# A change to a kernel

A Trainium2 kernel in Tile. Each change is traced through the code before it is run; then its result is given, and at the end why.

## The inputs

From the reference program:

~~~python
D_MODEL = 1024
BATCH = 1
SEQ = 256
DEPTH = 2
N_A_LAYERS = DEPTH // 2
N_B_LAYERS = DEPTH - N_A_LAYERS
HEAD_DIM = 64
Q_BLOCK = 128
LN_EPS = 1e-5
NEG_INF = -1e30
TINY = 1e-30
F32 = jnp.float32
A_WINDOWS = (128, 512, 2048)
A_DILATIONS = (1, 4, 16)
A_N_GROUPS = len(A_WINDOWS)
A_HEADS = D_MODEL // HEAD_DIM
A_WIDTH = A_HEADS * HEAD_DIM
A_IN_COLS = A_N_GROUPS * 3 * A_WIDTH
B_HEADS = D_MODEL // HEAD_DIM
B_KV_GROUPS = 4
B_HPG = B_HEADS // B_KV_GROUPS
B_WIDTH = B_HEADS * HEAD_DIM
B_N_BRANCH = 3
B_Q_COLS = B_WIDTH + B_N_BRANCH * B_HEADS
B_KV_COLS = 2 * B_N_BRANCH * B_KV_GROUPS * HEAD_DIM
CMP_LEN = 32
CMP_STRIDE = 16
CMP_HIDDEN = 256
SLC_BLOCK = 64
N_SELECT = 16
WIN = 512
FORCE_SCORE = 1e4
N_EXPERT_GROUPS = 4
EXPERTS_PER_GROUP = 4
N_EXPERTS = N_EXPERT_GROUPS * EXPERTS_PER_GROUP
TOP_K_EXPERTS = 2
D_EXPERT = 256
MOE_CHUNK = 2048
DEEPNORM_ALPHA = (2.0 * DEPTH) ** 0.25
DEEPNORM_BETA = (8.0 * DEPTH) ** -0.25
~~~

The reference program's inputs, by name, type and shape:

~~~text
x: float32 [1, 256, 1024]
a_w_in: float32 [1, 1024, 9216]
a_w_out: float32 [1, 1024, 1024]
b_w_kv: float32 [1024, 1536]
b_cmp_pos: float32 [2, 32, 64]
b_cmp_w1: float32 [2, 2048, 256]
b_cmp_b1: float32 [2, 256]
b_cmp_w2: float32 [2, 256, 64]
b_cmp_b2: float32 [2, 64]
b_w_q: float32 [1, 1024, 1072]
b_b_q: float32 [1, 1072]
b_w_out: float32 [1, 1024, 1024]
moe_w_router: float32 [2, 1024, 20]
moe_b_router: float32 [2, 20]
moe_w_gate_up: float32 [2, 16, 1024, 512]
moe_w_down: float32 [2, 16, 256, 1024]
ln_mix_g: float32 [2, 1024]
ln_mix_b: float32 [2, 1024]
ln_ffn_g: float32 [2, 1024]
ln_ffn_b: float32 [2, 1024]
~~~

## The kernel

This version passes the check below.

~~~python
import numpy as np
import concourse.bass as bass
import concourse.tile as tile
from concourse import mybir
from contextlib import ExitStack
F32 = mybir.dt.float32
F32R = mybir.dt.float32r
BF16 = mybir.dt.bfloat16
I32 = mybir.dt.int32
U32 = mybir.dt.uint32
AH1, AH2, AH3, AH4 = 7, 12, 4, 8
PL = 0
AF = mybir.ActivationFunctionType
ALU = mybir.AluOpType
AX = mybir.AxisListType
PSUM = bass.MemoryType.PSUM
P = 128
T = 256
D = 1024
NH = 16
HD = 64
NE = 16
CAP = 64
ALPHA = float((2.0 * 2) ** 0.25)
EPS = 1e-5
NEG = -1e30
TINY = 1e-30
SLOPE = [float(np.float32(2.0 ** (-8.0 * (h + 1) / 16))) for h in range(NH)]
PERM = np.array([4 * k + a for a in range(4) for k in range(64)])
def _pack(parts):
    off, cols, n = {}, [], 0
    for k, v in parts.items():
        v = np.asarray(v, np.float32)
        off[k] = (n, n + v.shape[1])
        n += v.shape[1]
        cols.append(v)
    return np.ascontiguousarray(np.concatenate(cols, 1)), off
def _constants():
    pr = np.arange(P)
    t = PERM
    c = {}
    c["ident"] = np.eye(P)
    c["tri"] = np.triu(np.ones((P, P)), 1)
    qs = np.zeros((P, 8))
    for pp in range(8):
        qs[:64, pp] = 0.125 / SLOPE[2 * pp]
        qs[64:, pp] = 0.125 / SLOPE[2 * pp + 1]
    c["qs"] = qs
    c["iota"] = np.broadcast_to(np.arange(1, CAP + 1), (P, CAP))
    c["wdesc"] = np.broadcast_to(np.arange(4, 0, -1), (P, 4))
    c["io16"] = np.broadcast_to(np.arange(16), (P, 16))
    c["eps"] = np.full((P, 1), EPS)
    c["hmask"] = pr[:, None] // 32 == np.arange(4)[None, :]
    rv = np.zeros((P, 2))
    bc = np.full((P, 2, 16), NEG)
    for tc in range(2):
        dd = (tc * P + pr)[:, None] - (np.arange(16) * 16 + 31)[None, :]
        bc[:, tc] = np.where((dd >= 0) & (np.arange(16)[None, :] < 15), -dd, NEG)
        rv[:, tc] = (tc * P + pr) >= 31
    c["rowv"] = rv
    c["bcmp"] = bc.reshape(P, 32)
    sel = np.zeros((P, 20))
    for k in range(4):
        for e in range(20):
            sel[32 * k + e, e] = 1
    c["lsel"] = sel
    ad = np.full((P, 2, 512), NEG)
    for qc in range(2):
        tq = t[qc * P : (qc + 1) * P][:, None]
        d0 = tq - t[None, :]
        ad[:, qc, 0:256] = np.where((d0 >= 0) & (d0 <= 128), -d0, NEG)
        d1 = tq - t[qc * P : (qc + 1) * P][None, :]
        ad[:, qc, 256:384] = np.where((d1 >= 0) & (d1 % 4 == 0), -d1, NEG)
        ad[:, qc, 384:512] = np.where((d1 >= 0) & (d1 % 16 == 0), -d1, NEG)
    d0 = pr[:, None] - pr[None, :]
    near = np.where(d0 >= 0, -d0, NEG)
    far = -(d0 + 128)
    return _pack(c), ad.reshape(P, 1024).astype(np.float32), np.concatenate([near, far, near], 1).astype(np.float32)
(CONST, COFF), ADIST, BDIST = _constants()
NCONST = CONST.shape[1]
NU = 16
NB = 32 + 256 + 256 + 384 + 64 + 1 + 9 + 384
def trunk(tc, A, out, stop=None, dbg=None):
    nc = tc.nc
    V = nc.vector
    S = nc.scalar
    with ExitStack() as ctx:
        cpool = ctx.enter_context(tc.tile_pool(name="cpool", bufs=1))
        up = ctx.enter_context(tc.tile_pool(name="up", bufs=NU))
        hlp = ctx.enter_context(tc.tile_pool(name="hlp", bufs=4))
        pp = ctx.enter_context(tc.tile_pool(name="pp", bufs=4))
        ptp = ctx.enter_context(tc.tile_pool(name="ptp", bufs=5))
        kp = ctx.enter_context(tc.tile_pool(name="kp", bufs=5))
        sm = ctx.enter_context(tc.tile_pool(name="sm", bufs=3))
        mp = ctx.enter_context(tc.tile_pool(name="mp", bufs=2))
        def U(shape, name, dt=F32):
            return up.tile(shape, dt, tag="u", name=name)
        def HL(shape, name, dt=F32R):
            return hlp.tile(shape, dt, tag="hl", name=name)
        psum = {t: ctx.enter_context(tc.tile_pool(name="ps" + t, bufs=n, space=PSUM)) for t, n in (("A", 2), ("Y", 1), ("R", 1), ("S", 2), ("T", 1), ("O", 1))}
        rot, turn = {}, {}
        def banks(**uses):
            for k, v in uses.items():
                rot[k] = v
                turn[k] = 0
        def B(use, shape, name):
            tag = rot[use][turn[use] % len(rot[use])]
            turn[use] += 1
            return psum[tag].tile(shape, F32, tag=tag, name=name)
        def cst(key):
            a, b = COFF[key]
            return cs[:, a:b]
        def mm(out, l, r, start, stop):
            nc.tensor.matmul(out, l, r, start=start, stop=stop)
        def mm3(out, lH, lL, rH, rL, first, last):
            mm(out, lH, rH, first, False)
            mm(out, lH, rL, False, False)
            mm(out, lL, rH, False, last)
        def splitT(dstH, dstL, src):
            S.copy(dstH, src)
            V.tensor_tensor(dstL, src, dstH.bitcast(F32), op=ALU.subtract)
        stream = []
        for i in range(4):
            for b in range(9):
                stream.append((A["a_win"][i, b], "u"))
        for i in range(4):
            stream.append((A["a_wout"][i], "u"))
        def experts(layer):
            for p in range(8):
                for e in (2 * p, 2 * p + 1):
                    stream.append((A["gu"][layer, e, 0], "u"))
                    stream.append((A["gu"][layer, e, 1], "u"))
                    stream.append((A["dn"][layer, e], "hl"))
        experts(0)
        for b in (0, 1):
            stream.append((A["wkv"][b], "u"))
        for b in range(2):
            for hf in range(2):
                stream.append((A["w1"][b, hf], "u"))
        for b in (2, 3, 4, 5):
            stream.append((A["wkv"][b], "u"))
        for g in range(4):
            stream.append((A["wq"][g], "u"))
        for i in range(4):
            stream.append((A["b_wout"][i], "u"))
        experts(1)
        st = {"next": 0, "loaded": [], "ahead": 5, "cap": 10**9}
        def load_to(n):
            while len(st["loaded"]) < min(n, len(stream)):
                src, kind = stream[len(st["loaded"])]
                pieces = 4 if len(st["loaded"]) == 0 else 1
                t = U([P, 2048], "w") if kind == "u" else HL([P, 2048], "wd", F32)
                for q in range(pieces):
                    s = slice(q * 2048 // pieces, (q + 1) * 2048 // pieces)
                    nc.sync.dma_start(t[:, s], src[:, s])
                st["loaded"].append(t)
        def take():
            i = st["next"]
            st["next"] += 1
            load_to(min(i + 1 + st["ahead"], max(i + 1, st["cap"])))
            t = st["loaded"][i]
            st["loaded"][i] = None
            return t
        def split(w, pieces=1, pool=0):
            h = HL([P, 2048], "wh")
            l = HL([P, 2048], "wl")
            for q in range(pieces):
                s = slice(q * 2048 // pieces, (q + 1) * 2048 // pieces)
                S.copy(h[:, s], w[:, s])
                if pool:
                    a = slice(0, 2048 - pool)
                    b = slice(2048 - pool, 2048)
                    nc.gpsimd.tensor_tensor(l[:, b], w[:, b], h[:, b].bitcast(F32), op=ALU.subtract)
                    V.tensor_tensor(l[:, a], w[:, a], h[:, a].bitcast(F32), op=ALU.subtract)
                else:
                    V.tensor_tensor(l[:, s], w[:, s], h[:, s].bitcast(F32), op=ALU.subtract)
            return h, l
        cs = cpool.tile([P, NCONST], F32, name="cs")
        x = U([P, 2, D], "x")
        S.dma_start(cs[:, 0:P], A["cst"][:, 0:P])
        nc.sync.dma_start(x[:, 0], A["x"][0])
        nc.sync.dma_start(x[:, 1], A["x"][1])
        load_to(1)
        S.dma_start(cs[:, P:], A["cst"][:, P:])
        ident = cst("ident")
        adist_t = U([P, 1024], "adist")
        load_to(3)
        S.dma_start(adist_t, A["adist"])
        banks(A="AAYR", S="S", T="T", O="O")
        aH = U([P, 8, T], "xTH", F32R)
        aL = U([P, 8, T], "xTL", F32R)
        for c in range(2):
            for g in range(2):
                ps = B("A", [P, 4, P], "xps")
                for k in range(4):
                    kc = 4 * g + k
                    nc.tensor.transpose(ps[:, k], x[:, c, kc * P : (kc + 1) * P], ident)
                splitT(aH[:, 4 * g : 4 * g + 4, c * P : (c + 1) * P], aL[:, 4 * g : 4 * g + 4, c * P : (c + 1) * P], ps)
        def projT(w, aH, aL):
            ps = B("A", [P, 2, T], "psT_")
            wh, wl = [t.rearrange("p (k c) -> p k c", k=8) for t in w]
            for j in range(2):
                s = slice(j * P, (j + 1) * P)
                for k in range(8):
                    mm3(ps[:, j], wh[:, k, s], wl[:, k, s], aH[:, k], aL[:, k], k == 0, k == 7)
            return ps
        def projN(w, aH, aL):
            ps = B("A", [P, 2, T], "psN_")
            wh, wl = [t.rearrange("p (k c) -> p k c", k=8) for t in w]
            for j in range(2):
                s = slice(j * P, (j + 1) * P)
                for k in range(8):
                    mm3(ps[:, j], aH[:, k, s], aL[:, k, s], wh[:, k], wl[:, k], k == 0, k == 7)
            return ps
        def a_proj(i):
            q = U([P, 3, 2, T], "q")
            k = U([P, 3, 2, T], "k")
            v = U([P, 3, 2, T], "v")
            for g in range(3):
                for s in range(3):
                    w = split(take(), pieces=4 if i == g == s == 0 else 1)
                    if s == 0:
                        ps = projT(w, aH, aL)
                        for j in range(2):
                            S.activation(q[:, g, j], ps[:, j], AF.Copy, scale=cst("qs")[:, 2 * i + j : 2 * i + j + 1])
                    elif s == 1:
                        ps = projT(w, aH, aL)
                        V.tensor_copy(k[:, g], ps)
                    else:
                        ps = projN(w, aH, aL)
                        S.copy(v[:, g], ps)
            return q, k, v
        adist = adist_t.rearrange("p (c n) -> p c n", c=2)
        def a_attn(i, qkv, oH, oL, qc):
            q, k, v = qkv
            qs = slice(qc * P, (qc + 1) * P)
            po = B("O", [P, 2, P], "po")
            for pr in range(2):
                p = pp.tile([P, 2, 512], F32, tag="p", name="p")
                sc = [B("S", [P, 512], "sc") for hh in range(2)]
                for g, (c0, c1, ks) in enumerate(((0, 256, slice(0, 256)), (256, 384, qs), (384, 512, qs))):
                    for hh in range(2):
                        r = slice(64 * hh, 64 * hh + 64)
                        mm(sc[hh][:, c0:c1], q[r, g, pr, qs], k[r, g, pr, ks], True, True)
                for hh in range(2):
                    h = 4 * i + 2 * pr + hh
                    nm = sm.tile([P, 1], F32, tag="nm", name="nm")
                    l = sm.tile([P, 1], F32, tag="l", name="l")
                    V.tensor_tensor_reduce(out=p[:, hh], in0=sc[hh], in1=adist[:, qc], scale=-SLOPE[h], scalar=3e38, op0=ALU.add, op1=ALU.min, accum_out=nm)
                    S.activation(p[:, hh], p[:, hh], AF.Exp, bias=nm, scale=-1.0, accum_out=l)
                    V.reciprocal(l, l)
                    V.tensor_scalar(p[:, hh], p[:, hh], l, None, op0=ALU.mult)
                for hh in range(2):
                    pt = B("T", [P, 4, P], "pt")
                    for b in range(4):
                        nc.tensor.transpose(pt[:, b], p[:, hh, b * P : (b + 1) * P], ident)
                    pT = ptp.tile([P, 4, P], F32, tag="pT", name="pT")
                    if hh == 0:
                        S.copy(pT, pt)
                    else:
                        V.tensor_copy(pT, pt)
                    cols = slice(128 * pr + 64 * hh, 128 * pr + 64 * hh + 64)
                    for b, (g, kc) in enumerate(((0, 0), (0, 1), (1, qc), (2, qc))):
                        mm(po[64 * hh : 64 * hh + 64, pr], v[:, g, kc, cols], pT[:, b], b == 0, b == 3)
            splitT(oH[:, 2 * i : 2 * i + 2, qs], oL[:, 2 * i : 2 * i + 2, qs], po)
        def dump(ap):
            nc.sync.dma_start(dbg, ap)
        class OutProj:
            def __init__(self, tags):
                self.bank = [[B(t, [P, 512], "mix") for n in range(2)] for t in tags]
                self.w = {}
            def part(self, i, cs, keep=False):
                wh, wl = self.w.pop(i) if i in self.w else split(take())
                if keep:
                    self.w[i] = (wh, wl)
                for c in cs:
                    s = slice(c * P, (c + 1) * P)
                    for k2 in range(2):
                        k = 2 * i + k2
                        for n in range(2):
                            o = k2 * D + n * 512
                            mm3(self.bank[c][n], oH[:, k, s], oL[:, k, s], wh[:, o : o + 512], wl[:, o : o + 512], k == 0, k == 7)
            def add(self, c, h):
                for n in range(2):
                    s = slice(n * 512, (n + 1) * 512)
                    V.scalar_tensor_tensor(h[:, c, s], h[:, c, s], ALPHA, self.bank[c][n], op0=ALU.mult, op1=ALU.add)
        def load_ln(which, layer):
            t = U([P, 2, D], "lngb")
            nc.sync.dma_start(t[:, 0], A["ln_%s_g" % which][layer].partition_broadcast(P))
            nc.sync.dma_start(t[:, 1], A["ln_%s_b" % which][layer].partition_broadcast(P))
            return t
        def norm(r, h, gb):
            st = sm.tile([P, 2, 6], F32, tag="st", name="st")
            for n in range(2):
                V.bn_stats(st[:, n], r[:, n * 512 : (n + 1) * 512])
            mv = sm.tile([P, 2], F32, tag="mv", name="mv")
            V.bn_aggr(mv, st)
            y = sm.tile([P, 1], F32, tag="y", name="y")
            y2 = sm.tile([P, 1], F32, tag="y2", name="y2")
            S.activation(y, mv[:, 1:2], AF.Ln, bias=cst("eps"), scale=1.0)
            S.activation(y, y, AF.Exp, scale=-0.5)
            V.scalar_tensor_tensor(y2, mv[:, 1:2], EPS, y, op0=ALU.add, op1=ALU.mult)
            V.tensor_scalar(y2, y2, y, -0.5, op0=ALU.mult, op1=ALU.mult)
            V.scalar_tensor_tensor(y, y2, 1.5, y, op0=ALU.add, op1=ALU.mult)
            for n in range(2):
                s = slice(n * 512, (n + 1) * 512)
                V.scalar_tensor_tensor(h[:, s], r[:, s], mv[:, 0:1], gb[:, 0, s], op0=ALU.subtract, op1=ALU.mult)
                V.scalar_tensor_tensor(h[:, s], h[:, s], y, gb[:, 1, s], op0=ALU.mult, op1=ALU.add)
        tri = cpool.tile([P, P], BF16, name="tri")
        nc.gpsimd.tensor_copy(tri, cst("tri"))
        ones = cpool.tile([P, P], BF16, name="ones")
        nc.gpsimd.memset(ones, 1.0)
        iota = cst("iota")
        wrs = []
        for layer in range(2):
            wr = cpool.tile([P, 8, 32], F32, name="wr%d" % layer)
            nc.gpsimd.memset(wr, 0.0)
            S.dma_start(wr[:, :, 0:20], A["wr"][layer])
            wrs.append(wr)
        brs = cpool.tile([P, 2, 20], F32, name="brs")
        S.dma_start(brs, A["moe_b_router"].partition_broadcast(P))
        def transposeT(h, c, evac):
            for g in range(2):
                ps = B("S", [P, 4, P], "hps")
                for k in range(4):
                    kc = 4 * g + k
                    nc.tensor.transpose(ps[:, k], h[:, c, kc * P : (kc + 1) * P], ident)
                evac(g, ps)
        def route(layer, h, c, cc, sel):
            wr = wrs[layer]
            hT = pp.tile([P, 8, P], F32, tag="p", name="hT")
            transposeT(h, c, lambda g, ps: S.copy(hT[:, 4 * g : 4 * g + 4], ps))
            lt = B("T", [P, P], "lt")
            for k in range(8):
                b = 32 * (k % 4)
                mm(lt[b : b + 32], wr[:, k], hT[:, k], k < 4, k >= 4)
            ls = kp.tile([P, P], F32, tag="k", name="ls")
            V.tensor_copy(ls, lt)
            lg = B("O", [P, 20], "lg")
            mm(lg, ls, cst("lsel"), True, True)
            L = mp.tile([P, 20], F32, tag="L", name="L")
            V.tensor_add(L, lg, brs[:, layer])
            gm = sm.tile([P, 4], F32, tag="gm", name="gm")
            s4 = sm.tile([P, 4], F32, tag="s4", name="s4")
            V.tensor_reduce(gm[:, 0:1], L[:, 0:4], AX.X, ALU.max)
            V.scalar_tensor_tensor(s4, L[:, 0:4], gm[:, 0:1], cst("wdesc"), op0=ALU.is_equal, op1=ALU.mult)
            V.tensor_reduce(gm[:, 1:2], s4, AX.X, ALU.max)
            V.tensor_scalar(s4, s4, gm[:, 1:2], NEG, op0=ALU.not_equal, op1=ALU.mult)
            em = mp.tile([P, 16], F32, tag="em", name="em")
            V.tensor_tensor(em.rearrange("p (g e) -> p g e", g=4), L[:, 4:20].rearrange("p (g e) -> p g e", g=4), s4.unsqueeze(2).to_broadcast([P, 4, 4]), op=ALU.add)
            ev = sm.tile([P, 8], F32, tag="ev", name="ev")
            ei = sm.tile([P, 8], U32, tag="ei", name="ei")
            V.max(ev, em)
            V.max_index(ei, ev, em)
            o12 = mp.tile([P, 2, 16], F32, tag="o12", name="o12")
            V.tensor_tensor(o12, cst("io16").unsqueeze(1).to_broadcast([P, 2, 16]), ei[:, 0:2].unsqueeze(2).to_broadcast([P, 2, 16]), op=ALU.is_equal)
            V.tensor_add(sel[:, c], o12[:, 0], o12[:, 1])
            def weights():
                wt = sm.tile([P, 4], F32, tag="wt", name="wt")
                ex = sm.tile([P, 4], F32, tag="ex", name="ex")
                V.tensor_scalar(wt[:, 0:1], gm[:, 0:1], -1.0, None, op0=ALU.mult)
                S.activation(ex, L[:, 0:4], AF.Exp, bias=wt[:, 0:1], scale=1.0, accum_out=wt[:, 1:2])
                V.tensor_sub(wt[:, 2:3], ev[:, 1:2], ev[:, 0:1])
                S.activation(wt[:, 2:3], wt[:, 2:3], AF.Exp)
                V.scalar_tensor_tensor(wt[:, 1:2], wt[:, 2:3], 1.0, wt[:, 1:2], op0=ALU.add, op1=ALU.mult)
                V.reciprocal(wt[:, 1:2], wt[:, 1:2])
                V.tensor_mul(wt[:, 3:4], wt[:, 2:3], wt[:, 1:2])
                V.tensor_scalar(o12[:, 0], o12[:, 0], wt[:, 1:2], None, op0=ALU.mult)
                V.scalar_tensor_tensor(cc[:, c], o12[:, 1], wt[:, 3:4], o12[:, 0], op0=ALU.mult, op1=ALU.add)
            return weights
        def moe_round(layer, hH, hL, r, pos, cc, io, first, hook=None, weights=None):
            for qd in range(4):
                es = slice(4 * qd, 4 * qd + 4)
                oh = ptp.tile([P, 2, 4, CAP], F32R, tag="pT", name="oh")
                for c in range(2):
                    V.tensor_tensor(oh[:, c], io.unsqueeze(1).to_broadcast([P, 4, CAP]), pos[:, c, es].unsqueeze(2).to_broadcast([P, 4, CAP]), op=ALU.is_equal)
                if qd == 0 and weights:
                    for w in weights:
                        w()
                xg = U([P, 8, 256], "xg")
                for k2 in range(4):
                    ps = B("A", [P, 2, 256], "gps")
                    for kk in range(2):
                        k = 2 * k2 + kk
                        n = 0
                        for hx in (hH, hL):
                            for c in range(2):
                                mm(ps[:, kk], hx[:, c, k * P : (k + 1) * P], oh[:, c].rearrange("p e s -> p (e s)"), n == 0, n == 3)
                                n += 1
                    if k2 % 2 == 0:
                        S.copy(xg[:, 2 * k2 : 2 * k2 + 2], ps)
                    else:
                        V.tensor_copy(xg[:, 2 * k2 : 2 * k2 + 2], ps)
                C = ptp.tile([P, 2, 4, CAP], F32, tag="pT", name="C")
                for c in range(2):
                    nc.gpsimd.tensor_tensor(C[:, c], oh[:, c].bitcast(F32), cc[:, c, es].unsqueeze(2).to_broadcast([P, 4, CAP]), op=ALU.mult)
                ohT = ptp.tile([P, 2, T], F32R, tag="pT", name="ohT")
                yH = U([P, 2, D], "yH", F32R)
                yL = U([P, 2, D], "yL", F32R)
                for j in range(2):
                    pair = 2 * qd + j
                    ct = B("T", [P, T], "ct")
                    Cf = C.rearrange("p c e s -> p c (e s)")
                    for c in range(2):
                        nc.tensor.transpose(ct[:, c * P : (c + 1) * P], Cf[:, c, j * P : (j + 1) * P], ident)
                    V.tensor_scalar(ohT[:, j], ct, 0.0, None, op0=ALU.not_equal)
                    junk = kp.tile([P, T], F32, tag="k", name="junk")
                    cslot = sm.tile([P, 1], F32, tag="cslot", name="cslot")
                    S.activation(junk, ct, AF.Copy, accum_out=cslot)
                    wd = []
                    G = B("S", [P, 512], "G")
                    def gate_up(wg, ees):
                        for k in range(8):
                            for ee, w in zip(ees, wg):
                                mm(G[64 * ee : 64 * ee + 64], xg[:, k, j * P + 64 * ee : j * P + 64 * ee + 64], w[k // 4][:, (k % 4) * 512 : (k % 4 + 1) * 512], k == 0, k == 7)
                    if first:
                        wg = []
                        for ee in range(2):
                            wg.append([take(), take()])
                            wd.append(take())
                        gate_up(wg, (0, 1))
                    else:
                        for ee in range(2):
                            e = 2 * pair + ee
                            w = [U([P, 2048], "w"), U([P, 2048], "w")]
                            wd.append(HL([P, 2048], "wd", F32))
                            for z, src in ((w[0], A["gu"][layer, e, 0]), (w[1], A["gu"][layer, e, 1]), (wd[ee], A["dn"][layer, e])):
                                nc.sync.dma_start(z, src)
                            gate_up([w], (ee,))
                    sil = kp.tile([P, 256], F32, tag="k", name="sil")
                    S.activation(sil, G[:, 0:256], AF.Silu)
                    hid = kp.tile([P, 256], F32, tag="k", name="hid")
                    V.scalar_tensor_tensor(hid, sil, cslot, G[:, 256:512], op0=ALU.mult, op1=ALU.mult)
                    ht = B("O", [P, 2, P], "ht")
                    for f in range(2):
                        nc.tensor.transpose(ht[:, f], hid[:, f * P : (f + 1) * P], ident)
                    hidT = kp.tile([P, 2, P], F32, tag="k", name="hidT")
                    S.copy(hidT, ht)
                    for n in range(2):
                        Y = B("A", [P, 512], "Y")
                        for f in range(2):
                            for ee in range(2):
                                s = slice(64 * ee, 64 * ee + 64)
                                o = f * D + n * 512
                                mm(Y[s], hidT[:, f, s], wd[ee][:, o : o + 512], f == 0, f == 1)
                        splitT(yH[:, j, n * 512 : (n + 1) * 512], yL[:, j, n * 512 : (n + 1) * 512], Y)
                if hook and qd == 2:
                    hook()
                for c in range(2):
                    for n in range(2):
                        s = slice(n * 512, (n + 1) * 512)
                        ps = B("A", [P, 512], "sps")
                        m = 0
                        for j in range(2):
                            for yy in (yH, yL):
                                mm(ps, ohT[:, j, c * P : (c + 1) * P], yy[:, j, s], m == 0, m == 3)
                                m += 1
                        f = ALPHA if (first and qd == 0) else 1.0
                        V.scalar_tensor_tensor(r[:, c, s], r[:, c, s], f, ps, op0=ALU.mult, op1=ALU.add)
        def moe(layer, r, prep, hook, tail):
            hH = U([P, 2, D], "hH", F32R)
            hL = U([P, 2, D], "hL", F32R)
            cc = mp.tile([P, 2, NE], F32, tag="cc", name="cc")
            sel = mp.tile([P, 2, NE], BF16, tag="sel", name="sel")
            weights = []
            for c in range(2):
                prep(c)
                weights.append(route(layer, r, c, cc, sel))
                for n in range(2):
                    s = slice(n * 512, (n + 1) * 512)
                    S.copy(hH[:, c, s], r[:, c, s])
            rk = B("O", [P, 3, NE], "rk")
            mm(rk[:, 0], tri, sel[:, 0], True, True)
            mm(rk[:, 1], ones, sel[:, 0], True, False)
            mm(rk[:, 1], tri, sel[:, 1], False, True)
            mm(rk[:, 2], ones, sel[:, 0], True, False)
            mm(rk[:, 2], ones, sel[:, 1], False, True)
            pos = mp.tile([P, 2, NE], F32, tag="pos", name="pos")
            V.scalar_tensor_tensor(pos, rk[:, 0:2], 1.0, sel, op0=ALU.add, op1=ALU.mult)
            cm = sm.tile([P, 1], F32, tag="cm", name="cm")
            cmi = sm.tile([P, 1], I32, tag="cmi", name="cmi")
            def late():
                for c in range(2):
                    for n in range(2):
                        s = slice(n * 512, (n + 1) * 512)
                        V.tensor_tensor(hL[:, c, s], r[:, c, s], hH[:, c, s].bitcast(F32), op=ALU.subtract)
                for w in weights:
                    w()
                V.tensor_reduce(cm, rk[:, 2], AX.X, ALU.max)
                V.tensor_copy(cmi, cm)
            moe_round(layer, hH, hL, r, pos, cc, iota, True, hook, [late])
            tail()
            mx = nc.values_load(cmi[0:1, 0:1], min_val=0, max_val=T)
            with tc.If(mx > CAP):
                for rnd in range(1, 4):
                    io = sm.tile([P, CAP], F32, tag="io", name="io")
                    V.tensor_scalar(io, iota, float(CAP * rnd), None, op0=ALU.add)
                    moe_round(layer, hH, hL, r, pos, cc, io, False)
                tail()
        oH = U([P, 8, T], "oTH", F32R)
        oL = U([P, 8, T], "oTL", F32R)
        cur = a_proj(0)
        for i in range(3):
            for qc in range(2):
                a_attn(i, cur, oH, oL, qc)
            cur = a_proj(i + 1)
        a_attn(3, cur, oH, oL, 0)
        gb = load_ln("mix", 0)
        op = OutProj("AA")
        st["ahead"] = AH1
        st["cap"] = 42
        for i in range(3):
            op.part(i, (0, 1))
        op.part(3, (0,), keep=True)
        st["cap"] = 40 + 48
        load_to(40 + AH2)
        op.add(0, x)
        a_attn(3, cur, oH, oL, 1)
        op.part(3, (1,))
        op.add(1, x)
        if stop == "mix":
            for c in range(2):
                norm(x[:, c], x[:, c], gb)
            dump(x)
            return
        st["ahead"] = AH2
        gbs = {}
        def prep(c, r=x, gb=gb):
            norm(r[:, c], r[:, c], gb)
        def tail0():
            if "h" not in gbs:
                gbs["h"] = (U([P, 2, D], "h1"), U([P, 8, T], "hTH", F32R), U([P, 8, T], "hTL", F32R))
            h, hTH, hTL = gbs["h"]
            for c in range(2):
                norm(x[:, c], h[:, c], gbs["ffn"])
                def evac(g, ps):
                    vH = hTH[:, 4 * g : 4 * g + 4].rearrange("p q (k a) -> p q a k", a=4)
                    vL = hTL[:, 4 * g : 4 * g + 4].rearrange("p q (k a) -> p q a k", a=4)
                    for a_ in range(2):
                        splitT(vH[:, :, 2 * c + a_], vL[:, :, 2 * c + a_], ps[:, :, 64 * a_ : 64 * a_ + 64])
                transposeT(h, c, evac)
        def hook0():
            gbs["ffn"] = load_ln("ffn", 0)
        moe(0, x, prep, hook0, tail0)
        h, hTH, hTL = gbs["h"]
        if stop == "moe":
            dump(h)
            return
        banks(A="A", S="SSY", T="TR", O="O")
        aH, aL = hTH, hTL
        st["cap"] = 10**9
        st["ahead"] = AH3
        bm = U([P, NB], "bm")
        S.dma_start(bm, A["bm"])
        o = [0]
        def piece(n):
            o[0] += n
            return bm[:, o[0] - n : o[0]]
        posT = piece(32).rearrange("p (b j) -> p b j", b=2)
        b1 = piece(256)
        w2 = piece(256).rearrange("p (b f d) -> p b f d", b=2, f=2)
        wgt = piece(384).rearrange("p (k n) -> p k n", k=8)
        b2v = piece(64)
        b2k = piece(1)
        bq = piece(9)
        bdist = piece(384)
        F = []
        for br in range(2):
            ps = projT(split(take(), pool=PL), aH, aL)
            Ft = U([P, 2, 520], "F")
            nc.gpsimd.memset(Ft[:, :, 512:520], 0.0)
            for g in range(4):
                for par in range(2):
                    src = ps[64 * (g % 2) : 64 * (g % 2) + 64, g // 2].rearrange("p (n j q) -> p q n j", j=8, q=2)[:, par]
                    rows = slice(64 * par, 64 * par + 64)
                    for ver in range(2):
                        V.tensor_tensor(
                            Ft[rows, ver, 128 * g : 128 * g + 128].rearrange("p (n j) -> p n j", j=8),
                            src,
                            posT[rows, br, 8 * ver : 8 * ver + 8].unsqueeze(1).to_broadcast([64, 16, 8]),
                            op=ALU.add,
                        )
            F.append(Ft)
        w1 = [[take() for hf in range(2)] for br in range(2)]
        hd = B("S", [P, 256], "hd")
        for jj in range(16):
            for br in range(2):
                mm(hd[64 * br : 64 * br + 64], F[br][:, jj // 8, jj : jj + 505 : 8], w1[br][jj // 8][:, (jj % 8) * 256 : (jj % 8 + 1) * 256], jj == 0, jj == 15)
        hs = kp.tile([P, 256], F32, tag="k", name="hs")
        V.tensor_add(hs, hd, b1)
        S.activation(hs, hs, AF.Gelu_apprx_tanh)
        hps = B("T", [P, 2, P], "hps2")
        for f in range(2):
            nc.tensor.transpose(hps[:, f], hs[:, f * P : (f + 1) * P], ident)
        hT = kp.tile([P, 2, P], F32, tag="k", name="chT")
        V.tensor_copy(hT, hps)
        hrep = U([P, 2, 4, 4, 32], "hrep")
        nc.gpsimd.memset(hrep, 0.0)
        for f in range(2):
            for j in range(4):
                nc.gpsimd.tensor_copy(hrep[:, f, :, j, 0:16], hT[:, f, 64:128].rearrange("p (g n) -> p g n", g=4))
        Kt = [U([P, 3, 528], "Kt", F32R) for n in range(3)]
        KH = [Kt[g // 3][:, g % 3] for g in range(4)]
        KL = [Kt[(4 + g) // 3][:, (4 + g) % 3] for g in range(4)]
        lo, hi = slice(0, 64), slice(64, 128)
        kc_ps = B("O", [64, 64], "kc_ps")
        for f in range(2):
            mm(kc_ps, w2[:, 0, f], hT[:, f, 0:64], f == 0, f == 1)
        kcs = sm.tile([64, 4, 16], F32, tag="kcs", name="kcs")
        V.tensor_scalar(kcs, kc_ps.rearrange("p (g n) -> p g n", g=4), b2k[0:64], None, op0=ALU.add)
        kcH = sm.tile([64, 4, 16], F32R, tag="kcH", name="kcH")
        S.copy(kcH, kcs)
        for g in range(4):
            for rows in (lo, hi):
                nc.gpsimd.tensor_copy(KH[g][rows, 256:272], kcH[:, g].bitcast(F32))
                nc.gpsimd.tensor_tensor(KL[g][rows, 256:272], kcs[:, g], kcH[:, g].bitcast(F32), op=ALU.subtract)
        VV = U([P, 2048], "VV")
        VB = VV[:, 0:1024].rearrange("p (b c n) -> p b c n", b=2, c=2)
        VC = VV[:, 1024:2048].rearrange("p (g j d) -> p g j d", g=4, j=4)
        hm = cst("hmask")
        for g in range(4):
            vc_ps = B("O", [P, 64], "vc_ps")
            for f in range(2):
                mm(vc_ps, hrep[:, f, g].rearrange("p j n -> p (j n)"), w2[:, 1, f], f == 0, f == 1)
            vcs = mp.tile([P, 64], F32, tag="vcs", name="vcs")
            V.tensor_add(vcs, vc_ps, b2v)
            nc.gpsimd.tensor_tensor(VC[:, g], vcs.unsqueeze(1).to_broadcast([P, 4, 64]), hm.unsqueeze(2).to_broadcast([P, 4, 64]), op=ALU.mult)
        for br in range(2):
            ps = projT(split(take(), pool=PL), aH, aL)
            for g in range(4):
                src = ps[64 * (g % 2) : 64 * (g % 2) + 64, g // 2].rearrange("p (c n) -> p c n", c=2)
                if br == 0:
                    dst = [K[g][:, 0:256].rearrange("p (c n) -> p c n", c=2) for K in (KH, KL)]
                    pieces = [(dst[0][:, 1], dst[1][:, 1], src[:, 0]), (dst[0][:, 0], dst[1][:, 0], src[:, 1])]
                else:
                    dst = [K[g][:, 272:528].rearrange("p (c n) -> p c n", c=2) for K in (KH, KL)]
                    pieces = [(dst[0], dst[1], src)]
                for dH, dL, s_ in pieces:
                    S.copy(dH[lo], s_)
                    S.copy(dH[hi], s_)
                    V.tensor_tensor(dL[lo], s_, dH[lo].bitcast(F32), op=ALU.subtract)
                    V.tensor_tensor(dL[hi], s_, dH[hi].bitcast(F32), op=ALU.subtract)
            ps = projN(split(take(), pool=PL), aH, aL)
            S.copy(VB[:, br], ps)
        wgH = HL([P, 8, P], "wgH")
        wgL = HL([P, 8, P], "wgL")
        zsrc = bm[:, 0:640].rearrange("p (a b) -> p a b", a=8)
        nc.gpsimd.tensor_scalar(wgH[:, :, 48:128], zsrc, 0.0, None, op0=ALU.mult)
        nc.gpsimd.tensor_scalar(wgL[:, :, 48:128], zsrc, 0.0, None, op0=ALU.mult)
        S.copy(wgH[:, :, 0:48], wgt)
        V.tensor_tensor(wgL[:, :, 0:48], wgt, wgH[:, :, 0:48].bitcast(F32), op=ALU.subtract)
        gp = B("A", [P, T], "gp")
        for k in range(8):
            mm3(gp, wgH[:, k], wgL[:, k], aH[:, k], aL[:, k], k == 0, k == 7)
        gT = kp.tile([64, T], F32, tag="k", name="gT")
        V.tensor_scalar(gT, gp[0:64], bq[0:64, 8:9], None, op0=ALU.add)
        gx = B("T", [P, 2, 64], "gx")
        for c in range(2):
            nc.tensor.transpose(gx[:, c], gT[:, c * P : (c + 1) * P], ident[0:64, 0:64])
        gates = mp.tile([P, 2, 3, 16], F32, tag="gates", name="gates", bufs=1)
        gf = gates.rearrange("p c b h -> p c (b h)")
        S.activation(gf, gx[:, :, 0:48], AF.Exp, scale=-1.0)
        V.tensor_scalar(gf, gf, 1.0, None, op0=ALU.add)
        V.reciprocal(gf, gf)
        rowv = cst("rowv")
        for c in range(2):
            V.tensor_scalar(gates[:, c, 0], gates[:, c, 0], rowv[:, c : c + 1], None, op0=ALU.mult)
        def b_q(g):
            ps = projT(split(take(), pool=PL), aH, aL)
            qS = U([P, 4, T], "qS", F32R)
            for pr in range(2):
                j = 2 * g + pr
                q = kp.tile([P, T], F32, tag="k", name="q")
                V.tensor_scalar(q, ps[:, pr], bq[:, j : j + 1], cst("qs")[:, j : j + 1], op0=ALU.add, op1=ALU.mult)
                S.copy(qS[lo, 2 * pr], q[lo])
                S.copy(qS[hi, 2 * pr + 1], q[hi])
                V.tensor_tensor(qS[hi, 2 * pr], q[lo], qS[lo, 2 * pr].bitcast(F32), op=ALU.subtract)
                V.tensor_tensor(qS[lo, 2 * pr + 1], q[hi], qS[hi, 2 * pr + 1].bitcast(F32), op=ALU.subtract)
            return qS
        bcmp = cst("bcmp").rearrange("p (c n) -> p c n", c=2)
        def b_attn(g, qS, oH, oL):
            for c in range(2):
                qs = slice(c * P, (c + 1) * P)
                nk = 128 * (c + 1)
                pc = mp.tile([P, 4, 32], F32, tag="pc", name="pc")
                nc.gpsimd.memset(pc, 0.0)
                ptiles = []
                for pr in range(2):
                    p = pp.tile([P, 2, 512], F32, tag="p", name="p")
                    ptiles.append(p)
                    nm = sm.tile([P, 3, 2], F32, tag="nmb", name="nmb")
                    l = sm.tile([P, 3, 2], F32, tag="lb", name="lb")
                    for hh in range(2):
                        hl = 2 * pr + hh
                        hg = 4 * g + hl
                        s0 = B("S", [P, 512], "s0")
                        if c == 0:
                            for n, K in enumerate((KH, KL)):
                                mm(s0[:, 0:272], qS[:, hl, qs], K[g][:, 128:400], n == 0, n == 1)
                            slc, cmp_, win = s0[:, 0:128], s0[:, 128:144], s0[:, 144:272]
                            bs, bw = bdist[:, 0:128], bdist[:, 0:128]
                        else:
                            s1 = B("S", [P, 512], "s1")
                            for n, K in enumerate((KH, KL)):
                                mm(s0[:, 0:272], qS[:, hl, qs], K[g][:, 0:272], n == 0, n == 1)
                            for n, K in enumerate((KH, KL)):
                                mm(s1[:, 0:256], qS[:, hl, qs], K[g][:, 272:528], n == 0, n == 1)
                            slc, cmp_, win = s0[:, 0:256], s0[:, 256:272], s1[:, 0:256]
                            bs, bw = bdist[:, 0:256], bdist[:, 128:384]
                        pq = p[:, hh]
                        for b, (dst, src, bias) in enumerate(((pc[:, hl, 0:16], cmp_, bcmp[:, c]), (pq[:, 0:nk], slc, bs), (pq[:, 256 : 256 + nk], win, bw))):
                            V.tensor_tensor_reduce(out=dst, in0=src, in1=bias, scale=-SLOPE[hg], scalar=3e38, op0=ALU.add, op1=ALU.min, accum_out=nm[:, b, hh : hh + 1])
                            S.activation(dst, dst, AF.Exp, bias=nm[:, b, hh : hh + 1], scale=-1.0, accum_out=l[:, b, hh : hh + 1])
                    V.tensor_scalar(l, l, TINY, None, op0=ALU.max)
                    V.reciprocal(l, l)
                    V.tensor_mul(l, l, gates[:, c, :, 4 * g + 2 * pr : 4 * g + 2 * pr + 2])
                    for hh in range(2):
                        hl = 2 * pr + hh
                        V.tensor_scalar(pc[:, hl, 0:16], pc[:, hl, 0:16], l[:, 0, hh : hh + 1], None, op0=ALU.mult)
                        V.tensor_scalar(p[:, hh, 0:nk], p[:, hh, 0:nk], l[:, 1, hh : hh + 1], None, op0=ALU.mult)
                        V.tensor_scalar(p[:, hh, 256 : 256 + nk], p[:, hh, 256 : 256 + nk], l[:, 2, hh : hh + 1], None, op0=ALU.mult)
                pct = B("T", [P, P], "pct")
                nc.tensor.transpose(pct, pc.rearrange("p j n -> p (j n)"), ident)
                pcT = mp.tile([P, P], F32, tag="pcT", name="pcT")
                S.copy(pcT, pct)
                po = B("O", [P, 2, P], "po")
                for pr in range(2):
                    for hh in range(2):
                        hl = 2 * pr + hh
                        pt = B("T", [P, 4, P], "ptb")
                        blocks = [(0, 0, 0), (1, 0, 256)] if c == 0 else [(0, 1, 0), (0, 0, 128), (1, 0, 256), (1, 1, 384)]
                        for b, (_, _, o_) in enumerate(blocks):
                            nc.tensor.transpose(pt[:, b], ptiles[pr][:, hh, o_ : o_ + P], ident)
                        pT = ptp.tile([P, 4, P], F32, tag="pT", name="pTb")
                        nb = len(blocks)
                        if hh == 0:
                            S.copy(pT[:, 0:nb], pt[:, 0:nb])
                        else:
                            V.tensor_copy(pT[:, 0:nb], pt[:, 0:nb])
                        po_ = po[64 * hh : 64 * hh + 64, pr]
                        for b, (br, kc, _) in enumerate(blocks):
                            mm(po_, VB[:, br, kc, 64 * g : 64 * g + 64], pT[:, b], b == 0, False)
                        mm(po_, VC[:, g, hl], pcT, False, True)
                for pr in range(2):
                    vH = oH[:, 2 * g + pr].rearrange("p (a k) -> p a k", a=4)[:, :, 32 * c : 32 * c + 32]
                    vL = oL[:, 2 * g + pr].rearrange("p (a k) -> p a k", a=4)[:, :, 32 * c : 32 * c + 32]
                    splitT(vH, vL, po[:, pr].rearrange("p (k a) -> p a k", a=4))
        oH = U([P, 8, T], "obTH", F32R)
        oL = U([P, 8, T], "obTL", F32R)
        cur = b_q(0)
        for g in range(4):
            b_attn(g, cur, oH, oL)
            if g < 3:
                cur = b_q(g + 1)
        st["ahead"] = AH4
        gb = load_ln("mix", 1)
        op = OutProj("AS")
        op.part(0, (0, 1))
        op.part(1, (0, 1))
        op.part(2, (0,), keep=True)
        op.part(3, (0,), keep=True)
        op.add(0, h)
        op.part(2, (1,))
        op.part(3, (1,))
        op.add(1, h)
        if stop == "mixb":
            for c in range(2):
                norm(h[:, c], h[:, c], gb)
            dump(h)
            return
        banks(A="AAYR", S="S", T="T", O="O")
        st["ahead"] = AH2
        def prep1(c, gb=gb):
            norm(h[:, c], h[:, c], gb)
        def tail1():
            if "h2" not in gbs:
                gbs["h2"] = U([P, 2, D], "h2")
            for c in range(2):
                norm(h[:, c], gbs["h2"][:, c], gbs["ffn"])
        def hook1():
            gbs["ffn"] = load_ln("ffn", 1)
        moe(1, h, prep1, hook1, tail1)
        for c in range(2):
            nc.sync.dma_start(out[c], gbs["h2"][:, c])
def layout(inp):
    f = lambda a: np.ascontiguousarray(np.asarray(a))
    o = {}
    x = np.asarray(inp["x"])[0]
    o["x"] = f(x[PERM].reshape(2, P, D))
    o["cst"] = CONST
    o["adist"] = ADIST
    w = np.asarray(inp["a_w_in"])[0].reshape(8, P, 9, 4, 256)
    o["a_win"] = f(w.transpose(3, 2, 1, 0, 4)).reshape(4, 9, P, 2048)
    def rows(w, n):
        return f(np.asarray(w).reshape(n, 2, P, D).transpose(0, 2, 1, 3)).reshape(n, P, 2048)
    o["a_wout"] = rows(np.asarray(inp["a_w_out"])[0], 4)
    o["b_wout"] = rows(np.asarray(inp["b_w_out"])[0], 4)
    o["wkv"] = f(np.asarray(inp["b_w_kv"]).reshape(8, P, 6, 256).transpose(2, 1, 0, 3)).reshape(6, P, 2048)
    wq = np.asarray(inp["b_w_q"])[0]
    o["wq"] = f(wq[:, :1024].reshape(8, P, 4, 256).transpose(2, 1, 0, 3)).reshape(4, P, 2048)
    o["w1"] = f(np.asarray(inp["b_cmp_w1"]).reshape(2, 2, 8, P, 256).transpose(0, 1, 3, 2, 4)).reshape(2, 2, P, 2048)
    bm = np.zeros((P, NB), np.asarray(inp["x"]).dtype)
    bq = np.asarray(inp["b_b_q"])[0]
    n = 0
    for a in (
        np.asarray(inp["b_cmp_pos"]).reshape(2, 16, P).transpose(2, 0, 1).reshape(P, 32),
        np.repeat(np.asarray(inp["b_cmp_b1"]), 64, axis=0),
        np.asarray(inp["b_cmp_w2"]).reshape(2, 2, P, 64).transpose(2, 0, 1, 3).reshape(P, 256),
        wq[:, 1024:].reshape(8, P, 48).transpose(1, 0, 2).reshape(P, 384),
        np.broadcast_to(np.asarray(inp["b_cmp_b2"])[1], (P, 64)),
        np.asarray(inp["b_cmp_b2"])[0].reshape(64, 1),
        bq[:1024].reshape(8, P).T,
        bq[1024:].reshape(48, 1),
        BDIST,
    ):
        bm[: a.shape[0], n : n + a.shape[1]] = a
        n += a.shape[1]
    o["bm"] = bm
    o["wr"] = f(np.asarray(inp["moe_w_router"]).reshape(2, 8, P, 20).transpose(0, 2, 1, 3))
    o["moe_b_router"] = f(inp["moe_b_router"])
    o["gu"] = f(np.asarray(inp["moe_w_gate_up"]).reshape(2, NE, 2, 4, P, 512).transpose(0, 1, 2, 4, 3, 5)).reshape(2, NE, 2, P, 2048)
    o["dn"] = f(np.asarray(inp["moe_w_down"]).reshape(2, NE, 2, P, D).transpose(0, 1, 3, 2, 4)).reshape(2, NE, P, 2048)
    for n in ("ln_mix_g", "ln_mix_b", "ln_ffn_g", "ln_ffn_b"):
        o[n] = f(inp[n])
    return o
def kernel(**inputs):
    import concourse.bacc as _bacc
    from concourse.bass_utils import run_bass_kernel_spmd as _run
    arrs = layout(inputs)
    nc = _bacc.Bacc("TRN2", target_bir_lowering=False, num_devices=1)
    aps, arrays = {}, {}
    for name, a in arrs.items():
        arrays["in_" + name] = a
        aps[name] = nc.dram_tensor("in_" + name, a.shape, mybir.dt.from_np(a.dtype), kind="ExternalInput").ap()
    out = nc.dram_tensor("out_0", (2, P, D), F32, kind="ExternalOutput").ap()
    with tile.TileContext(nc) as tc:
        trunk(tc, aps, out)
    r = _run(nc, [arrays], core_ids=[0])
    rows = r.results[0]["out_0"].reshape(T, D)
    res = np.empty((1, T, D), rows.dtype)
    res[0, PERM] = rows
    return res
~~~

## The check

Each version is built for the chip and then run in the instruction-level simulator with its race detector on. The run must end, and the outputs must be finite and agree with the reference within bounds. A version can fail by a data race, a semaphore race, a deadlock, NaN or inf, wrong values, a read of memory that it has not written, or a refusal by the build. The simulator fills memory that was never written with NaN and refuses most reads of bytes that still belong to an earlier tile. Tile gives a tile its slot at its first write; tiles of one tag take their slots in the order in which the code first writes them, while other ready work may be reordered; a deadlock over slots is found when the kernel is built.

## Change 1, to the kernel above

~~~diff
--- before.py
+++ after.py
@@ -8,6 +8,7 @@
 BF16 = mybir.dt.bfloat16
 I32 = mybir.dt.int32
 U32 = mybir.dt.uint32
+CX = 2
 AH1, AH2, AH3, AH4 = 7, 12, 4, 8
 PL = 0
 AF = mybir.ActivationFunctionType
@@ -49,7 +50,6 @@
     c["iota"] = np.broadcast_to(np.arange(1, CAP + 1), (P, CAP))
     c["wdesc"] = np.broadcast_to(np.arange(4, 0, -1), (P, 4))
     c["io16"] = np.broadcast_to(np.arange(16), (P, 16))
-    c["eps"] = np.full((P, 1), EPS)
     c["hmask"] = pr[:, None] // 32 == np.arange(4)[None, :]
     rv = np.zeros((P, 2))
     bc = np.full((P, 2, 16), NEG)
@@ -295,13 +295,18 @@
                 V.bn_stats(st[:, n], r[:, n * 512 : (n + 1) * 512])
             mv = sm.tile([P, 2], F32, tag="mv", name="mv")
             V.bn_aggr(mv, st)
+            ve = sm.tile([P, 1], F32, tag="ve", name="ve")
+            yi = sm.tile([P, 1], I32, tag="yi", name="yi")
             y = sm.tile([P, 1], F32, tag="y", name="y")
             y2 = sm.tile([P, 1], F32, tag="y2", name="y2")
-            S.activation(y, mv[:, 1:2], AF.Ln, bias=cst("eps"), scale=1.0)
-            S.activation(y, y, AF.Exp, scale=-0.5)
-            V.scalar_tensor_tensor(y2, mv[:, 1:2], EPS, y, op0=ALU.add, op1=ALU.mult)
-            V.tensor_scalar(y2, y2, y, -0.5, op0=ALU.mult, op1=ALU.mult)
-            V.scalar_tensor_tensor(y, y2, 1.5, y, op0=ALU.add, op1=ALU.mult)
+            V.tensor_scalar(ve, mv[:, 1:2], EPS, None, op0=ALU.add)
+            V.tensor_scalar(yi, ve.bitcast(I32), -0.5, 1597463007.0, op0=ALU.mult, op1=ALU.add)
+            y0 = yi.bitcast(F32)
+            for n in range(3):
+                V.tensor_mul(y2, ve, y0)
+                V.tensor_scalar(y2, y2, y0, -0.5, op0=ALU.mult, op1=ALU.mult)
+                V.scalar_tensor_tensor(y, y2, 1.5, y0, op0=ALU.add, op1=ALU.mult)
+                y0 = y
             for n in range(2):
                 s = slice(n * 512, (n + 1) * 512)
                 V.scalar_tensor_tensor(h[:, s], r[:, s], mv[:, 0:1], gb[:, 0, s], op0=ALU.subtract, op1=ALU.mult)
@@ -368,7 +373,7 @@
                 V.tensor_scalar(o12[:, 0], o12[:, 0], wt[:, 1:2], None, op0=ALU.mult)
                 V.scalar_tensor_tensor(cc[:, c], o12[:, 1], wt[:, 3:4], o12[:, 0], op0=ALU.mult, op1=ALU.add)
             return weights
-        def moe_round(layer, hH, hL, r, pos, cc, io, first, hook=None, weights=None):
+        def moe_round(layer, hH, hL, r, pos, cc, io, first, hook=None, weights=None, buf=None):
             for qd in range(4):
                 es = slice(4 * qd, 4 * qd + 4)
                 oh = ptp.tile([P, 2, 4, CAP], F32R, tag="pT", name="oh")
@@ -377,7 +382,7 @@
                 if qd == 0 and weights:
                     for w in weights:
                         w()
-                xg = U([P, 8, 256], "xg")
+                xg = U([P, 8, 256], "xg") if first else buf["xg"]
                 for k2 in range(4):
                     ps = B("A", [P, 2, 256], "gps")
                     for kk in range(2):
@@ -395,8 +400,8 @@
                 for c in range(2):
                     nc.gpsimd.tensor_tensor(C[:, c], oh[:, c].bitcast(F32), cc[:, c, es].unsqueeze(2).to_broadcast([P, 4, CAP]), op=ALU.mult)
                 ohT = ptp.tile([P, 2, T], F32R, tag="pT", name="ohT")
-                yH = U([P, 2, D], "yH", F32R)
-                yL = U([P, 2, D], "yL", F32R)
+                yH = U([P, 2, D], "yH", F32R) if first else buf["yH"]
+                yL = U([P, 2, D], "yL", F32R) if first else buf["yL"]
                 for j in range(2):
                     pair = 2 * qd + j
                     ct = B("T", [P, T], "ct")
@@ -406,7 +411,7 @@
                     V.tensor_scalar(ohT[:, j], ct, 0.0, None, op0=ALU.not_equal)
                     junk = kp.tile([P, T], F32, tag="k", name="junk")
                     cslot = sm.tile([P, 1], F32, tag="cslot", name="cslot")
-                    S.activation(junk, ct, AF.Copy, accum_out=cslot)
+                    S.activation(junk, ct, AF.Copy, scale=0.5, accum_out=cslot)
                     wd = []
                     G = B("S", [P, 512], "G")
                     def gate_up(wg, ees):
@@ -422,13 +427,14 @@
                     else:
                         for ee in range(2):
                             e = 2 * pair + ee
-                            w = [U([P, 2048], "w"), U([P, 2048], "w")]
-                            wd.append(HL([P, 2048], "wd", F32))
+                            w = buf["w"]
+                            wd.append(buf["wd"][ee])
                             for z, src in ((w[0], A["gu"][layer, e, 0]), (w[1], A["gu"][layer, e, 1]), (wd[ee], A["dn"][layer, e])):
                                 nc.sync.dma_start(z, src)
                             gate_up([w], (ee,))
                     sil = kp.tile([P, 256], F32, tag="k", name="sil")
-                    S.activation(sil, G[:, 0:256], AF.Silu)
+                    S.activation(sil, G[:, 0:256], AF.Tanh, scale=0.5)
+                    V.scalar_tensor_tensor(sil, sil, 1.0, G[:, 0:256], op0=ALU.add, op1=ALU.mult)
                     hid = kp.tile([P, 256], F32, tag="k", name="hid")
                     V.scalar_tensor_tensor(hid, sil, cslot, G[:, 256:512], op0=ALU.mult, op1=ALU.mult)
                     ht = B("O", [P, 2, P], "ht")
@@ -492,10 +498,11 @@
             tail()
             mx = nc.values_load(cmi[0:1, 0:1], min_val=0, max_val=T)
             with tc.If(mx > CAP):
+                buf = {"xg": U([P, 8, 256], "xg"), "yH": U([P, 2, D], "yH", F32R), "yL": U([P, 2, D], "yL", F32R), "w": [U([P, 2048], "w") for n in range(2)], "wd": [HL([P, 2048], "wd", F32) for n in range(2)]}
                 for rnd in range(1, 4):
                     io = sm.tile([P, CAP], F32, tag="io", name="io")
                     V.tensor_scalar(io, iota, float(CAP * rnd), None, op0=ALU.add)
-                    moe_round(layer, hH, hL, r, pos, cc, io, False)
+                    moe_round(layer, hH, hL, r, pos, cc, io, False, buf=buf)
                 tail()
         oH = U([P, 8, T], "oTH", F32R)
         oL = U([P, 8, T], "oTL", F32R)
@@ -512,7 +519,7 @@
         for i in range(3):
             op.part(i, (0, 1))
         op.part(3, (0,), keep=True)
-        st["cap"] = 40 + 48
+        st["cap"] = 40 + 48 + CX
         load_to(40 + AH2)
         op.add(0, x)
         a_attn(3, cur, oH, oL, 1)
@@ -588,7 +595,13 @@
                 mm(hd[64 * br : 64 * br + 64], F[br][:, jj // 8, jj : jj + 505 : 8], w1[br][jj // 8][:, (jj % 8) * 256 : (jj % 8 + 1) * 256], jj == 0, jj == 15)
         hs = kp.tile([P, 256], F32, tag="k", name="hs")
         V.tensor_add(hs, hd, b1)
-        S.activation(hs, hs, AF.Gelu_apprx_tanh)
+        hz = kp.tile([P, 256], F32, tag="k", name="hz")
+        V.tensor_mul(hz, hs, hs)
+        V.tensor_scalar(hz, hz, 0.044715, 1.0, op0=ALU.mult, op1=ALU.add)
+        V.tensor_mul(hz, hz, hs)
+        S.activation(hz, hz, AF.Tanh, scale=float(np.sqrt(2 / np.pi)))
+        V.scalar_tensor_tensor(hs, hz, 1.0, hs, op0=ALU.add, op1=ALU.mult)
+        V.tensor_scalar(hs, hs, 0.5, None, op0=ALU.mult)
         hps = B("T", [P, 2, P], "hps2")
         for f in range(2):
             nc.tensor.transpose(hps[:, f], hs[:, f * P : (f + 1) * P], ident)
~~~

### Trace

1. The diff, hunk by hunk.
- `CX = 2`: new constant.
- `c["eps"]` leaves the constants; later columns of `cs` shift by one.
- `norm`: new `sm` tags `ve` and `yi` (I32); Ln, Exp and one Newton step become a bit-pattern seed and three steps, all on VectorE.
- `moe_round` gains `buf`; `xg`, `yH`, `yL`, `w` (tag `u`) and `wd` (tag `hl`) come from it when `first` is false.
- `cslot`: the Copy of `ct` gets `scale=0.5`.
- `sil`: Silu becomes Tanh plus a VectorE op reading `G[:, 0:256]` (tag S).
- `buf` is created inside `tc.If(mx > CAP)`: five `u` tiles, two `hl` tiles.
- `st["cap"]` goes from 88 to 90.
- Gelu becomes six instructions with a new `kp` tile `hz`.

2. Constants. `cst("eps")` had one reader, the removed Ln. `COFF` and `NCONST` come from `_pack`, and the loads `cs[:, 0:P]` and `cs[:, P:]` cover the new width. No offset is written by hand.

3. The seed in `norm`. `ve` is written from `mv[:, 1:2]`, `yi` from `ve.bitcast(I32)`, `y2` from `ve` and `y0`, `y` last: each is written before its first read. The Trainium skill, "VectorE: DVE Perf Modes", says integer operands are converted to fp32 and are exact only below 2^24. For `ve` = 1.0 the pattern is 1065353216; times -0.5 plus 1597463007 gives about 1064786399, the float 0.966. Near 2^30 the fp32 spacing is 64 to 128, a relative error in the seed near 1e-5, small beside the seed's own 3.4 %. Since `ve` is positive the result lies between 5e8 and 1.6e9 and fits int32. Newton: trip 0 gives error 1.7e-3, trip 1 about 4.6e-6, trip 2 fp32 rounding. On trips 1 and 2 `y0` is `y`, updated in place element for element. All operands are SBUF tiles from partition 0, and the pointer scalar `y0` is an fp32 view.

4. Silu. silu(g) = 0.5·g·(1 + tanh(g/2)). The new lines give `sil` = (tanh(0.5·g) + 1)·g, twice silu. `cslot` sums the scaled Copy of `ct`, so it is half the routing weight, and `hid` = `sil`·`cslot`·`G[:, 256:512]` is unchanged. `ohT` is taken from `ct` itself, unscaled. The added VectorE op has one PSUM input, and it reads `sil`, so it follows the Tanh that reads the same bank. The factor cancels.

5. Gelu. `hz` = hs²·0.044715 + 1, times `hs`, then Tanh with scale √(2/π), then (`hz` + 1)·`hs`·0.5: the tanh form exactly. Tag `k` has five slots; `hs`, `hz` and then `chT` hold three at most.

6. Reuse of `buf`. For `ee` = 0 the DMAs fill `w[0]`, `w[1]`, `wd[0]` and `gate_up` reads `w`; for `ee` = 1 the same `w` tiles are rewritten after those matmuls in program order, a write-after-read on one tile that Tile tracks. `wd[0]` and `wd[1]` are distinct and are read by the `Y` matmuls before the next `j` reloads them. `xg` is rewritten in all eight `k`, and `yH`, `yL` in both `j` and both `n`, before their reads. Nothing stale survives a round.

7. What the cap does. Stream indices: `a_win` 0–35, `a_wout` 36–39, experts 40–87, `wkv[0]` 88, `wkv[1]` 89. `take()` loads up to `min(i + 1 + ahead, max(i + 1, cap))` with `ahead` = 12. At i = 75 both versions load to 88. Now i = 76 loads index 88 and i = 77 loads index 89; both fall in pair 6 (indices 76–81). Both are `u` tiles, and both are read only by `projT(split(take(), ...))` after the `If`. Two more `u` slots are therefore held from pair 6 across the whole block.

8. Slots in the first round. Does the longer prefetch exceed an earlier peak? In a middle pair such as i = 58, twelve entries ahead mean eight `u` weights beyond those in use. In pair 6 at i = 77, entries 78–89 are 79, 80, 82, 83, 85, 86 among the expert `u`-or-`hl` mix; by the pattern u, u, hl from index 40, the `hl` ones are 78, 81, 84, 87, leaving eight `u`. The same depth as the middle pairs. Slots come at the first write, in write order, and 88 and 89 are written after all expert weights, so only `yH`, `yL` of `qd` = 3, `lngb` and the tail tiles could be held up. Live at that point: `x`, `hH`, `hL`, `lngb`, `xg`, plus weights 76–86 that free as pairs run; `yH` is first written after pair 6's four gate weights are read, and those reads do not need `yH`. No cycle.

9. Slots across the `If` of layer 0. Live from outside: `x`, `hH`, `hL`, `gb` (`prep` is done, so released), `gbs["ffn"]`, `h1`, `hTH`, `hTL`: seven, plus tiles 88 and 89: nine. Inside, `buf` takes `xg`, `yH`, `yL` and two `w`: five. Total 14 of `NU` = 16. `bm` and `F` are created after the block. For `hl`: every `dn` tile up to index 87 has been consumed, entries 88 and 89 are `u`, and `buf` holds two of four. `tail()` inside the block creates no `u` tile, since `"h"` is already in `gbs`. The count fits with two to spare.

10. After the block, layer B begins. `cap` becomes 10**9 and `ahead` 4; `take()` at i = 88 calls `load_to(93)`, finds 90 loaded, adds 90–92 and returns tile 88. The index sequence is as before.

11. The `If` of layer 1. The stream is exhausted. Live: `h`, `hH`, `hL`, `lngb`, `h2`, five, plus five in `buf`: ten. `cap` plays no part there.

12. Neighbours and space. The removed ScalarE ops carried dependencies through `mv` and `y`, which now run along VectorE ops on tracked tiles. Tanh shares a table set with Exp per the Trainium skill, "ScalarE: Activation LUTs". New SBUF is tags `ve` and `yi` at three small slots each; `hz` uses an existing tag. Whether the builder accepts an int32 view with float immediates in `tensor_scalar`, the Trainium skill does not say beyond the conversion cited in step 3, which describes a legal operand.

13. Weighing. The three arithmetic rewrites reproduce the old values, and no read precedes its write. The riskiest new access is the prefetch of tiles 88 and 89 held across the conditional block, closed by the `buf = {...}` line, which bounds the block at five `u` tiles for 14 of 16 slots. Next in risk come a refusal of the int32 seed instruction and accuracy of the simulated Tanh; neither follows from the printed lines. The version is expected to pass.

Verdict before the run: it passes the check (chance of passing: 77 in 100).

### Result

The version passed the check.

## Why change 1 passed

A near version deadlocked:

~~~text
DeadlockException: Deadlock detected!
Tile pc_7390 (needed by I-7391, InstMemset from kernel.py::686) is waiting for a slot of tag 'pc' (without tag= or offset=, a tile's tag is its name) of pool 'mp' (bufs=2); all of that tag's slots are held by pc_7088, pc_7191.
Tile xg_4071 (needed by I-4065, BassTileConditionalBlock from kernel.py::494) is waiting for a slot of tag 'u' of pool 'up' (bufs=16); only 9 of that tag's slots are held (by h1_3980, hH_3065, hL_3066, hTH_3981, hTL_3982, lngb_3781, w_3866, w_3868, x_98), but this control-flow block can't start until as many are free as its body uses.
[cut]
~~~

From that version to this one (the hunks that bear on the fault; 5 others are left out):

~~~diff
--- before.py
+++ after.py
@@ -369,5 +374,5 @@
                 V.scalar_tensor_tensor(cc[:, c], o12[:, 1], wt[:, 3:4], o12[:, 0], op0=ALU.mult, op1=ALU.add)
             return weights
-        def moe_round(layer, hH, hL, r, pos, cc, io, first, hook=None, weights=None):
+        def moe_round(layer, hH, hL, r, pos, cc, io, first, hook=None, weights=None, buf=None):
             for qd in range(4):
                 es = slice(4 * qd, 4 * qd + 4)
@@ -378,5 +383,5 @@
                     for w in weights:
                         w()
-                xg = U([P, 8, 256], "xg")
+                xg = U([P, 8, 256], "xg") if first else buf["xg"]
                 for k2 in range(4):
                     ps = B("A", [P, 2, 256], "gps")
@@ -396,6 +401,6 @@
                     nc.gpsimd.tensor_tensor(C[:, c], oh[:, c].bitcast(F32), cc[:, c, es].unsqueeze(2).to_broadcast([P, 4, CAP]), op=ALU.mult)
                 ohT = ptp.tile([P, 2, T], F32R, tag="pT", name="ohT")
-                yH = U([P, 2, D], "yH", F32R)
-                yL = U([P, 2, D], "yL", F32R)
+                yH = U([P, 2, D], "yH", F32R) if first else buf["yH"]
+                yL = U([P, 2, D], "yL", F32R) if first else buf["yL"]
                 for j in range(2):
                     pair = 2 * qd + j
@@ -423,11 +428,12 @@
                         for ee in range(2):
                             e = 2 * pair + ee
-                            w = [U([P, 2048], "w"), U([P, 2048], "w")]
-                            wd.append(HL([P, 2048], "wd", F32))
+                            w = buf["w"]
+                            wd.append(buf["wd"][ee])
                             for z, src in ((w[0], A["gu"][layer, e, 0]), (w[1], A["gu"][layer, e, 1]), (wd[ee], A["dn"][layer, e])):
                                 nc.sync.dma_start(z, src)
                             gate_up([w], (ee,))
                     sil = kp.tile([P, 256], F32, tag="k", name="sil")
-                    S.activation(sil, G[:, 0:256], AF.Silu)
+                    S.activation(sil, G[:, 0:256], AF.Tanh, scale=0.5)
+                    V.scalar_tensor_tensor(sil, sil, 1.0, G[:, 0:256], op0=ALU.add, op1=ALU.mult)
                     hid = kp.tile([P, 256], F32, tag="k", name="hid")
                     V.scalar_tensor_tensor(hid, sil, cslot, G[:, 256:512], op0=ALU.mult, op1=ALU.mult)
@@ -493,8 +499,9 @@
             mx = nc.values_load(cmi[0:1, 0:1], min_val=0, max_val=T)
             with tc.If(mx > CAP):
+                buf = {"xg": U([P, 8, 256], "xg"), "yH": U([P, 2, D], "yH", F32R), "yL": U([P, 2, D], "yL", F32R), "w": [U([P, 2048], "w") for n in range(2)], "wd": [HL([P, 2048], "wd", F32) for n in range(2)]}
                 for rnd in range(1, 4):
                     io = sm.tile([P, CAP], F32, tag="io", name="io")
                     V.tensor_scalar(io, iota, float(CAP * rnd), None, op0=ALU.add)
-                    moe_round(layer, hH, hL, r, pos, cc, io, False)
+                    moe_round(layer, hH, hL, r, pos, cc, io, False, buf=buf)
                 tail()
         oH = U([P, 8, T], "oTH", F32R)
@@ -513,5 +520,5 @@
             op.part(i, (0, 1))
         op.part(3, (0,), keep=True)
-        st["cap"] = 40 + 48 + 2
+        st["cap"] = 40 + 48 + CX
         load_to(40 + AH2)
         op.add(0, x)
~~~

The tight place is tag `u` at `tc.If(mx > CAP)` in layer 0. As the message puts it, this control-flow block can't start until as many slots are free as its body uses.

With the cap at `40 + 48 + CX` = 90, stream entries 88 and 89 (`wkv`) are loaded before the block and read only after it. The message lists nine held slots: `x`, `hH`, `hL`, `lngb`, `h1`, `hTH`, `hTL` and two `w`, likely those two entries. That leaves 7 of 16.

In the near version every pass of `moe_round` made fresh `U(...)` tiles for `xg`, `yH`, `yL` and `w`: 4 × (3 + 2·2·2) = 44 per round, 132 in three rounds. Its demand exceeded 7, so `xg_4071` waited; the `pc` wait is likely a consequence. The same lines stand in the starting kernel, where the cap of 88 left seven held and nine free, and that built.

The line `buf = {...}` and its uses in `moe_round` fix the body at five `u` tiles, and `tail()` adds none. Nine plus five is 14 of 16. For tag `hl` the body holds two of four. Whether the block executed on these inputs is not shown; the slot fit is a build result either way.

The trace in hindsight. The forecast was right. Step 9 decided it: nine `u` slots held, the same nine the message lists, plus five in `buf`.

Step 8 says entries 78–89 "are 79, 80, 82, 83, 85, 86 among the expert" mix. The eight `u` entries are those six plus 88 and 89; the total of eight stands. The step also names `lngb` among the tiles that 88 and 89 could hold up; `hook()` runs at `qd == 2`, before pair 6 loads 88, so `lngb` is written first. The step's "No cycle" rested on a partial count, which the build settles.

Step 12 left acceptance of the int32 seed open, resting on unknown builder behaviour. The result settles that for the build, and the Tanh accuracy for the simulator only; the chip is not run. Step 6 is confirmed only if the block executed, which no run shows.

To carry over. When a prefetch is extended so that its tiles stay live across a `tc.If`, count the slots of that tag held outside the block and add what the body needs. Tiles created once for the body give a countable bound.
